# A change to a kernel

A Trainium2 kernel in Tile. Each change is traced through the code before it is run; then its result is given, and at the end why.

## The inputs

From the reference program:

~~~python
D_MODEL = 1024
BATCH = 1
SEQ = 1024
DEPTH = 2
N_META = 16
CHUNK = 64
N_PAD = (-N_META) % CHUNK
DN_HEADS = 4
DN_HEAD_DIM = 128
DN_WIDTH = DN_HEADS * DN_HEAD_DIM
SC_GROUPS = 4
SC_WIDTH = D_MODEL - DN_WIDTH
MIX_WIDTH = DN_WIDTH + SC_WIDTH
DN_CONV = 3
SC_CONV = 3
D_FF = ((-(-8 * D_MODEL // 3) + 255) // 256) * 256
RMS_EPS = 1e-6
L2_EPS = 1e-6
IN_SIZES = (3 * DN_WIDTH, DN_WIDTH, 2 * DN_HEADS, 2 * DN_HEADS, SC_WIDTH, SC_WIDTH, SC_WIDTH)
IN_WIDTH = 4 * DN_WIDTH + 4 * DN_HEADS + 3 * SC_WIDTH
kernel_name = "hymba_gdn_shortconv_encoder"
_drawn_inputs = setup_inputs
def setup_inputs(seed: int = 0) -> dict:
    key = jax.random.key(seed)
    ks = jax.random.split(key, 16)
    f32 = jnp.float32
    x = jax.random.normal(ks[0], (BATCH, SEQ, D_MODEL), f32)
    meta_tokens = jax.random.normal(ks[1], (N_META, D_MODEL), f32)
    norm1_w = 1.0 + 0.01 * jax.random.normal(ks[2], (DEPTH, D_MODEL), f32)
    w_in = jax.random.normal(ks[3], (DEPTH, D_MODEL, IN_WIDTH), f32) * D_MODEL ** -0.5
    conv_qkv_w = jax.random.normal(ks[4], (DEPTH, DN_CONV, 3 * DN_WIDTH), f32) * DN_CONV ** -0.5
    a_log = jnp.log(jax.random.uniform(ks[5], (DEPTH, 2, DN_HEADS), f32, minval=1.0, maxval=16.0))
    dt = jnp.exp(jax.random.uniform(ks[6], (DEPTH, 2, DN_HEADS), f32,
                                    minval=math.log(1e-3), maxval=math.log(1e-1)))
    dt_bias = dt + jnp.log(-jnp.expm1(-dt))
    dn_norm_w = 1.0 + 0.01 * jax.random.normal(ks[7], (DEPTH, DN_HEAD_DIM), f32)
    sc_conv_w = jax.random.normal(ks[8], (DEPTH, SC_CONV, SC_WIDTH), f32) * SC_CONV ** -0.5
    w_out = jax.random.normal(ks[9], (DEPTH, MIX_WIDTH, D_MODEL), f32) * MIX_WIDTH ** -0.5
    norm2_w = 1.0 + 0.01 * jax.random.normal(ks[10], (DEPTH, D_MODEL), f32)
    w_gate_up = jax.random.normal(ks[11], (DEPTH, D_MODEL, 2 * D_FF), f32) * D_MODEL ** -0.5
    w_down = jax.random.normal(ks[12], (DEPTH, D_FF, D_MODEL), f32) * D_FF ** -0.5
    final_norm_w = 1.0 + 0.01 * jax.random.normal(ks[13], (D_MODEL,), f32)
    return {"x": x, "meta_tokens": meta_tokens, "norm1_w": norm1_w, "w_in": w_in,
            "conv_qkv_w": conv_qkv_w, "a_log": a_log, "dt_bias": dt_bias,
            "dn_norm_w": dn_norm_w, "sc_conv_w": sc_conv_w, "w_out": w_out,
            "norm2_w": norm2_w, "w_gate_up": w_gate_up, "w_down": w_down,
            "final_norm_w": final_norm_w}
def setup_inputs(seed=0):
    import zlib
    import numpy as np
    out = dict(_drawn_inputs(seed))
    spreads = {}
    factors = {'meta_tokens': 2.865,
     'norm1_w': 3.116,
     'dn_norm_w': 8.0,
     'norm2_w': 6.153,
     'final_norm_w': 5.486}
    for name, (base, spread) in spreads.items():
        noise = np.random.default_rng([zlib.crc32(name.encode()), seed]).standard_normal(out[name].shape)
        drawn = base * np.exp(spread * noise) if base else spread * noise
        out[name] = __import__('jax').numpy.asarray(drawn.astype(out[name].dtype))
    for name, factor in factors.items():
        out[name] = (out[name] * factor).astype(out[name].dtype)
    return out
~~~

## The kernel

This version passes the check below. Parts that the changes do not touch are left out, as marked.

~~~python
from contextlib import ExitStack
import concourse.bass as bass
import concourse.tile as tile
from concourse import mybir
from concourse._compat import with_exitstack
F32 = mybir.dt.float32
F32R = mybir.dt.float32r
BF16 = mybir.dt.bfloat16
AF = mybir.ActivationFunctionType
ALU = mybir.AluOpType
DEPTH = 2
D = 1024
KT = 8
NMETA = 16
L = 1040
H = 4
HD = 128
FT = 22
EPS = 1e-6
NEG = -1e30
C_ID, C_UT, C_LT, C_NF, C_NB, C_SEL, C_SEL2, C_MISC = 0, 128, 256, 384, 512, 640, 704, 720
C_W = 724
P_L = 65
P_N1, P_N2, P_CV, P_SC, P_DN = 0, 8, 16, 52, 64
P_W = 2 * P_L + 8
FULL = [(0, 348), (348, 694), (694, 1040)]
TAIL = [(16, 528), (528, 1040)]
FIN = [(16, 528), (528, 784), (784, 1040)]
GROUPS = [list(range(0, 6)), list(range(6, 12)), list(range(12, 17)), list(range(17, 22))]
@with_exitstack
def trunk(ctx: ExitStack, tc: tile.TileContext, xT, w_in, w_ba, w_out, w_gu, w_dn,
          par_d, alog_d, dtb_d, cst_d, eye_d, out):
    nc = tc.nc
    sb = ctx.enter_context(tc.tile_pool(name="sb", bufs=1))
    wp = ctx.enter_context(tc.tile_pool(name="wp", bufs=3))
    dram = ctx.enter_context(tc.tile_pool(name="dram", bufs=1, space=bass.MemoryType.DRAM))
    psacc = ctx.enter_context(tc.tile_pool(name="psacc", bufs=3, space=bass.MemoryType.PSUM))
    psa = ctx.enter_context(tc.tile_pool(name="psa", bufs=5, space=bass.MemoryType.PSUM))
    cnt = [0]
    def nm(p):
        cnt[0] += 1
        return f"{p}_{cnt[0]}"
    def big(tag, dt=F32):
        return sb.tile([128, 4, L], dt, tag=tag, name=nm(tag))
    def row(tag, dt=F32, bufs=1):
        return sb.tile([128, L], dt, tag=tag, bufs=bufs, name=nm(tag))
    def t2k(tag):
        return sb.tile([128, 4, 128], F32, tag="ck2", bufs=5, name=nm(tag))
    def c4k(tag="c"):
        return sb.tile([128, L], F32, tag="c", bufs=2, name=nm(tag))
    def pa(p=128):
        return psa.tile([128, 512], F32, tag="a", name=nm("pa"))
    def pacc():
        return psacc.tile([128, 512], F32, tag="acc", name=nm("acc"))
    def at_prio(p):
        tc.cur_priority = p
    mm = nc.tensor.matmul
    act = nc.scalar.activation
    tt = nc.vector.tensor_tensor
    stt = nc.vector.scalar_tensor_tensor
    ts = nc.vector.tensor_scalar
    ptt = nc.gpsimd.tensor_tensor
    dma = nc.sync.dma_start
    ident = sb.tile([128, 128], F32, name="ident")
    utri = sb.tile([128, 128], F32, name="utri")
    ltri = sb.tile([128, 128], F32, name="ltri")
    sel = sb.tile([128, 8, 8], F32, name="sel")
    sel2 = sb.tile([32, 16], F32, name="sel2")
    misc = sb.tile([128, 4], F32, name="misc")
    par = sb.tile([128, P_W], F32, name="par")
# ... lines 71 to 78 left out
    ones = sb.tile([128, 128], F32, name="ones")
    nc.vector.memset(ones, 1.0)
    epsc = sb.tile([128, 1], F32, name="epsc")
    nc.vector.memset(epsc, EPS)
    onec = sb.tile([128, 1], F32, name="onec")
    nc.vector.memset(onec, 1.0)
    identb = sb.tile([128, 128], BF16, name="identb")
    negm = [sb.tile([128, 128], BF16, name="negf"), sb.tile([128, 128], BF16, name="negb")]
    ctmp = c4k()
    dma(ctmp[:, 0:256], cst_d[:, C_NF:C_NF + 256])
    nc.vector.tensor_copy(identb, ident)
    nc.vector.tensor_copy(negm[0], ctmp[:, 0:128])
    nc.vector.tensor_copy(negm[1], ctmp[:, 128:256])
    alog = sb.tile([128, 2, 8], F32, name="alog")
    dtb = sb.tile([128, 2, 8], F32, name="dtb")
    dma(alog, alog_d.partition_broadcast(128))
    dma(dtb, dtb_d.partition_broadcast(128))
    def wload(src, nk, m=128):
        res = []
        for k0 in range(0, nk, 4):
            kk = min(4, nk - k0)
            raw = wp.tile([128, 4, 128], F32, tag="raw", bufs=2, name=nm("raw"))
            hi = wp.tile([128, 4, 128], F32R, tag="whi", name=nm("whi"))
            lo = wp.tile([128, 4, 128], F32R, tag="wlo", name=nm("wlo"))
            dma(raw[:, 0:kk, :], src[:, k0:k0 + kk, :])
            act(out=hi[:, 0:kk, :], in_=raw[:, 0:kk, :], func=AF.Copy)
            ptt(out=lo[:, 0:kk, :], in0=raw[:, 0:kk, :], in1=hi[:, 0:kk, :].bitcast(F32), op=ALU.subtract)
            for k in range(kk):
                res.append((hi[:, k, :], lo[:, k, :]))
        return res
    def dense(ws, xs, chunks, evac, pool=None):
        for (n0, n1) in chunks:
            n = n1 - n0
            ps = (pool or pacc)()
            K = len(xs)
            for k in range(K):
                (wh, wl), (xh, xl) = ws[k], xs[k]
                mm(ps[:, :n], wh, xh[:, n0:n1], start=(k == 0), stop=False)
                mm(ps[:, :n], wh, xl[:, n0:n1], start=False, stop=False)
                mm(ps[:, :n], wl, xh[:, n0:n1], start=False, stop=(k == K - 1))
            evac(ps[:, :n], n0, n1)
    def split_scaled(h, wcol, xh, xl):
        act(out=xh, in_=h, func=AF.Copy, scale=wcol)
        stt(out=xl, in0=h, scalar=wcol, in1=xh.bitcast(F32), op0=ALU.mult, op1=ALU.subtract)
    def add_sq(h, ss, first):
        if first:
            act(out=ss, in_=h, func=AF.Square)
        else:
            sq = c4k("sq")[:, 0:h.shape[1]]
            act(out=sq, in_=h, func=AF.Square)
            tt(out=ss, in0=ss, in1=sq, op=ALU.add)
    def finish_rstd(ss, chunks):
        for (n0, n1) in chunks:
            n = n1 - n0
            ps = pa()
            mm(ps[:, :n], ones, ss[:, n0:n1], start=True, stop=True)
            act(out=ss[:, n0:n1], in_=ps[:, :n], func=AF.Sqrt, scale=1.0 / D, bias=epsc)
            nc.vector.reciprocal(out=ss[:, n0:n1], in_=ss[:, n0:n1])
    S = [(("a0", "a1", "a2"), "a3"), (("b0", "b1", "b2"), "b3")]
    def new_x(tags):
        (t0, t1, t2), r = tags
        A, B, C = big(t0, F32R), big(t1, F32R), big(t2, F32R)
        R = [row(r, F32R, 4) for _ in range(4)]
        return [(A[:, k, :], B[:, k, :]) for k in range(4)] + [(C[:, k, :], R[k]) for k in range(4)]
    x = new_x(S[0])
    h0 = [big(S[1][0][0]), big(S[1][0][1])]
    ss = row("rstd")
    hv = [h0[m // 4][:, m % 4, :] for m in range(KT)]
    pre = {i: wload(w_in[0, i], KT) for i in range(1)}
    for m in range(KT):
        dma(hv[m], xT[m])
        split_scaled(hv[m], par[:, P_N1 + m:P_N1 + m + 1], *x[m])
    for m in range(KT):
        add_sq(hv[m], ss, m == 0)
    finish_rstd(ss, FULL)
    hsrc = xT
    for l in range(DEPTH):
        last = l == DEPTH - 1
        X, Y = S[l % 2], S[1 - l % 2]
        pcol = lambda c: par[:, l * P_L + c:l * P_L + c + 1]
        rstd = ss
        base = tc.cur_priority
        def inproj(i, evac, pool=None):
            ws = pre.pop(i) if i in pre else wload(w_in[l, i], KT)
            dense(ws, x, FULL, evac, pool)
        def to_row(t):
            def f(ps, n0, n1):
                tt(out=t[:, n0:n1], in0=ps, in1=rstd[:, n0:n1], op=ALU.mult)
            return f
        def trow():
            return row(Y[1], F32, 4)
        def conv(src, dst, wc):
            act(out=dst, in_=src, func=AF.Copy, scale=pcol(wc + 1))
            stt(out=dst[:, 1:L], in0=src[:, 0:L - 1], scalar=pcol(wc), in1=dst[:, 1:L], op0=ALU.mult, op1=ALU.add)
            stt(out=dst[:, 0:L - 1], in0=src[:, 1:L], scalar=pcol(wc + 2), in1=dst[:, 0:L - 1], op0=ALU.mult, op1=ALU.add)
        szd = dram.tile([4, 128, L], F32, name=nm("szd"))
        yd = dram.tile([4, 128, L], F32, name=nm("yd"))
        vkd = dram.tile([9, 128, 2, 512], F32, name=nm("vkd"))
        aqd = dram.tile([9, 2, 128, 2, 512], F32, name=nm("aqd"))
        rnd = dram.tile([8, L], F32, name=nm("rnd"))
        od = dram.tile([9, 128, 512], F32, name=nm("od"))
        hd = dram.tile([KT, 128, L], F32, name=nm("hd"))
        m0d = dram.tile([2, 2, 4, 16, 16], F32, name=nm("m0d"))
        kq = {"q": big(Y[0][1]), "k": big(Y[0][0])}
        QT, KTt = kq["q"], kq["k"]
        l2 = [pa() for _ in FULL]
        for i in range(8):
            t = trow()
            inproj(i, to_row(t), pa if l == 0 and i == 1 else None)
            dst = (QT if i < 4 else KTt)[:, i % 4, :]
            conv(t, dst, P_CV + 3 * i)
            act(out=dst, in_=dst, func=AF.Silu)
            sq = c4k("sq")
            act(out=sq, in_=dst, func=AF.Square)
            for j, (n0, n1) in enumerate(FULL):
                mm(l2[j][0:8, :n1 - n0], sel[:, i, :], sq[:, n0:n1], start=(i == 0), stop=(i == 7), skip_group_check=True)
        r8 = c4k("r8")[0:8]
        for j, (n0, n1) in enumerate(FULL):
            act(out=r8[:, n0:n1], in_=l2[j][0:8, :n1 - n0], func=AF.Sqrt, scale=l2scale, bias=l2bias)
        nc.vector.reciprocal(out=r8, in_=r8)
        dma(rnd, r8)
        for i in range(4):
            t = trow()
            inproj(8 + i, to_row(t))
            v = trow()
# ... lines 204 to 226 left out
        wr = wp.tile([128, 4, 128], F32, tag="raw", bufs=2, name=nm("war"))[:, 0, :].rearrange("p (k m) -> p k m", k=8)
        wb = wp.tile([128, 4, 128], F32R, tag="whi", name=nm("wba"))[:, 0:2, :].rearrange("p a (b m) -> p (a b) m", m=32)
        dma(wr, w_ba[l])
        act(out=wb[:, :, 0:16], in_=wr, func=AF.Copy)
        tt(out=wb[:, :, 16:32], in0=wr, in1=wb[:, :, 0:16].bitcast(F32), op=ALU.subtract)
        bat = c4k("bat")
        for (n0, n1) in FULL:
# ... lines 234 to 242 left out
        def small(n):
            return sb.tile([128, 2, 9, 4], F32, tag=n, name=nm(n))
        def fl(t):
            return t.rearrange("p a b c -> p (a b c)")
# ... lines 247 to 261 left out
        tt(out=sv[1], in0=sv[1], in1=sv[2], op=ALU.mult)
        tt(out=sv[2], in0=sv[1], in1=sv[1], op=ALU.mult)
# ... lines 264 to 283 left out
        tt(out=fl(bkd), in0=psG[:, 72:144], in1=fl(negG), op=ALU.add)
        act(out=fl(bkd), in_=fl(bkd), func=AF.Exp)
        tt(out=fl(bkd), in0=fl(bkd), in1=fl(beta), op=ALU.mult)
# ... lines 287 to 308 left out
        Pd = [sb.tile([128, 4 * L], F32, tag=f"P{d}", name=nm("P")) for d in range(2)]
        Pv = [p[:, 0:4096].rearrange("p (q i) -> p q i", i=128) for p in Pd]
        at0 = [sb.tile([16, 4, 16], F32, tag=f"at0{d}", name=nm("at0")) for d in range(2)]
        P0 = [sb.tile([16, 4, 16], F32, tag=f"P0{d}", name=nm("P0")) for d in range(2)]
        qd0 = sb.tile([128, 4, 16], F32, tag="qd0", name=nm("qd0"))
        dirs0 = [0] if last else [0, 1]
        mts = sb.tile([128, 4 * L], F32, tag=Y[0][2], name=nm("mt"))[0:4, 0:1536].rearrange("p (d w a b) -> p d w a b", d=2, w=3, a=16)
        for c in range(9):
            n = 16 if c == 0 else 128
            s0 = 0 if c == 0 else 16 + 128 * (c - 1)
            ps = pa()
            for h in range(H):
                nc.tensor.transpose(ps[0:n, h * 128:(h + 1) * 128], KTt[:, h, s0:s0 + n], ident)
            kt = t2k("kt")
            act(out=kt[0:n].rearrange("p a b -> p (a b)"), in_=ps[0:n], func=AF.Copy)
            dma(vkd[c, 0:n, 1, :], kt[0:n].rearrange("p a b -> p (a b)"))
            kqp = [pa(), pa()]
            for h in range(H):
                o = (h % 2) * 256
                mm(kqp[h // 2][0:n, o:o + n], KTt[:, h, s0:s0 + n], KTt[:, h, s0:s0 + n], start=True, stop=True)
                mm(kqp[h // 2][0:n, o + 128:o + 128 + n], KTt[:, h, s0:s0 + n], QT[:, h, s0:s0 + n], start=True, stop=True)
            for d in (dirs0 if c == 0 else (0, 1)):
                tri = (utri, ltri)[d]
                gr = pa().rearrange("p (h i) -> p h i", h=4)
                for h in range(H):
                    mm(gr[:, h, 0:n], g[0:n, d, c, h:h + 1].to_broadcast([n, 128]), tri[0:n, 0:n], start=(h == 0), stop=True, skip_group_check=True)
                aq = c4k("aq")
                at = aq[:, 0:512].rearrange("p (h i) -> p h i", h=4)
                qd = aq[:, 512:1024].rearrange("p (h i) -> p h i", h=4)
                if c > 0 or d == 1:
                    eg = t2k("eg")
                    act(out=eg[:, :, 0:n], in_=gr[:, :, 0:n], func=AF.Exp)
                    tt(out=qd0 if c == 0 else qd, in0=QT[:, :, s0:s0 + n], in1=eg[:, :, 0:n], op=ALU.mult)
                mm(gr[0:n, :, 0:n], identb[0:n, 0:n], negm[d][0:n, 0:n].unsqueeze(1).to_broadcast([n, 4, n]), start=False, stop=True, skip_group_check=True)
                dt_ = t2k("dt")
                for h in range(H):
                    act(out=dt_[0:n, h, 0:n], in_=gr[0:n, h, 0:n], func=AF.Exp, bias=negG[0:n, d, c, h:h + 1])
                for j in range(2):
                    qk = kqp[j].rearrange("p (a b i) -> p a b i", a=2, b=2)[0:n, :, 1, 0:n]
# ... lines 348 to 355 left out
                else:
                    Wm, Zm, Tm = (mts[:, d, w] for w in range(3))
                    dma(m0d[d, 0].rearrange("h j i -> j h i"), P0[d])
                    dma(Wm, m0d[d, 0])
                    dma(Zm, eye_d[0:4, :, :][:, 0:16, 0:16])
                    for s in (range(15, 0, -1) if d == 0 else range(0, 15)):
                        r0, r1, a0, a1 = (0, s, s, 16) if d == 0 else (s + 1, 16, 0, s + 1)
                        sh = [4, r1 - r0, a1 - a0]
                        ptt(out=Tm[:, r0:r1, a0:a1], in0=Wm[:, r0:r1, s:s + 1].to_broadcast(sh), in1=Zm[:, s:s + 1, a0:a1].to_broadcast(sh), op=ALU.mult)
                        ptt(out=Zm[:, r0:r1, a0:a1], in0=Zm[:, r0:r1, a0:a1], in1=Tm[:, r0:r1, a0:a1], op=ALU.subtract)
                    dma(m0d[d, 1], Zm)
                    dma(P0[d], m0d[d, 1].rearrange("h j i -> j h i"))
        Z0 = P0
        for d in range(2):
            tmp = big(Y[0][2])
            W = tmp[:, 0, 0:1024].rearrange("p (a b) -> p a b", a=32)
            Tm = tmp[:, 1, 0:1024].rearrange("p (a b) -> p a b", a=32)
            Xi = tmp[:, 2, 0:1024].rearrange("p (a b) -> p a b", a=32)
            XB = tmp[:, 3, 0:1024].rearrange("p (q c) -> p q c", q=32)
            P_ = Pv[d]
            B = [slice(32 * b, 32 * b + 32) for b in range(4)]
            dma(Xi, eye_d)
            for b in range(4):
                nc.vector.transpose(out=W[B[b]], in_=P_[B[b], :, B[b]].rearrange("p q i -> p i q"))
            for j in (range(0, 31) if d == 0 else range(31, 0, -1)):
                i0, i1, a0, a1 = (j + 1, 32, 0, j + 1) if d == 0 else (0, j, j, 32)
                sh = [128, i1 - i0, a1 - a0]
                tt(out=Tm[:, i0:i1, a0:a1], in0=W[:, i0:i1, j:j + 1].to_broadcast(sh), in1=Xi[:, j:j + 1, a0:a1].to_broadcast(sh), op=ALU.mult)
                tt(out=Xi[:, i0:i1, a0:a1], in0=Xi[:, i0:i1, a0:a1], in1=Tm[:, i0:i1, a0:a1], op=ALU.subtract)
            for b in range(4):
                nc.vector.transpose(out=P_[B[b], :, B[b]].rearrange("p q i -> p i q"), in_=Xi[B[b]])
                nc.vector.transpose(out=XB[B[b]].rearrange("p q c -> p c q"), in_=Xi[B[b]].rearrange("p i c -> p c i"))
            pairs = [(0, 1), (2, 3)] if d == 0 else [(3, 2), (1, 0)]
            QS = tmp[:, 2, 0:1024].rearrange("p (q c) -> p q c", q=32)
            X64 = tmp[:, 0:2, :].rearrange("p a b -> p (a b)")[:, 0:2048].rearrange("p (q c) -> p q c", q=32)
            for pi, (f, s) in enumerate(pairs):
                for qh in range(2):
                    qs = slice(16 * qh, 16 * qh + 16)
                    ps = pa().rearrange("p (q c) -> p q c", c=32)
                    for q in range(16):
                        mm(ps[B[s], q, :], P_[B[f], 16 * qh + q, B[s]], XB[B[f], 16 * qh + q, :], start=True, stop=True)
                    act(out=QS[B[s], qs, :], in_=ps[B[s]], func=AF.Copy, scale=-1.0)
                    ps = pa().rearrange("p (q c) -> p q c", c=32)
                    for q in range(16):
                        mm(ps[B[f], q, :], QS[B[s], 16 * qh + q, :], P_[B[s], 16 * qh + q, B[s]], start=True, stop=True)
# ... lines 401 to 410 left out
            F_, S_ = (slice(0, 64), slice(64, 128)) if d == 0 else (slice(64, 128), slice(0, 64))
            for qh in range(4):
                qs = slice(8 * qh, 8 * qh + 8)
                ps = pa().rearrange("p (q c) -> p q c", c=64)
                for q in range(8):
                    mm(ps[S_, q, :], P_[F_, 8 * qh + q, S_], X64[F_, 8 * qh + q, :], start=True, stop=True)
                act(out=X64[S_, qs, :], in_=ps[S_], func=AF.Copy, scale=-1.0)
                ps = pa().rearrange("p (q c) -> p q c", c=64)
                for q in range(8):
                    mm(ps[F_, q, :], X64[S_, 8 * qh + q, :], P_[S_, 8 * qh + q, S_], start=True, stop=True)
                act(out=P_[F_, qs, S_], in_=ps[F_], func=AF.Copy)
        O = big(Y[0][2])
        rec = sb.tile([128, 4 * L], F32, tag=Y[0][1], name=nm("rec"))
        St = [t2k("S") for _ in range(2)]
        done = set()
        def v4(t, p=128):
            return t[0:p].rearrange("p (h e) -> p h e", h=4)
        def scan_step(d, c, first, final):
            n = 16 if c == 0 else 128
            s0 = 0 if c == 0 else 16 + 128 * (c - 1)
            base = d * 2048
            V, K, A, Qd = (rec[:, base + 512 * i:base + 512 * i + 512].rearrange("p (h e) -> p h e", h=4) for i in range(4))
            dma(V[0:n].rearrange("p h e -> p (h e)"), vkd[c, 0:n, 0, :])
            if not final:
# ... lines 435 to 443 left out
                Zs = [Z0[d][:, h, :] for h in range(4)]
                As = [at0[d][:, h, :] for h in range(4)]
                Qs = [qd0[:, h, :] for h in range(4)]
            if first:
                r = V
            else:
                ks = v4(pa())
                for h in range(H):
                    mm(ks[0:n, h, :], KTt[:, h, s0:s0 + n], St[d][:, h, :], start=True, stop=True)
                r = t2k("r")
                for h in range(H):
                    stt(out=r[0:n, h, :], in0=ks[0:n, h, :], scalar=negE[0:n, d, c, h:h + 1], in1=V[0:n, h, :], op0=ALU.mult, op1=ALU.add)
            vr = v4(pa())
            for h in range(H):
                mm(vr[0:n, h, :], Zs[h], r[0:n, h, :], start=True, stop=True)
            vv = c4k("vv")
            vn, vs = v4(vv[:, 0:512]), v4(vv[:, 512:1024])
            need_o = not (c == 0 and d == 0)
            for h in range(H):
                if not final:
                    act(out=vs[0:n, h, :], in_=vr[0:n, h, :], func=AF.Copy, scale=bkd[0:n, d, c, h:h + 1])
            if need_o:
                for h in range(H):
                    act(out=vn[0:n, h, :], in_=vr[0:n, h, :], func=AF.Copy, scale=beta[0:n, d, c, h:h + 1])
            if not final:
                su = v4(pa())
                for h in range(H):
                    mm(su[:, h, :], K[0:n, h, :], vs[0:n, h, :], start=True, stop=True)
            extra = None
            if c == 0 and d == 1:
                vr2 = v4(pa())
                for h in range(H):
                    mm(vr2[0:n, h, :], Z0[0][:, h, :], V[0:n, h, :], start=True, stop=True)
                extra = v4(vv[:, 512:1024])
                for h in range(H):
                    act(out=extra[0:n, h, :], in_=vr2[0:n, h, :], func=AF.Copy, scale=beta[0:n, 0, 0, h:h + 1])
            if need_o:
                po = v4(pa())
                for h in range(H):
                    if not first:
                        mm(po[0:n, h, :], Qs[h], St[d][:, h, :], start=True, stop=False, skip_group_check=True)
                    mm(po[0:n, h, :], As[h], vn[0:n, h, :], start=first, stop=extra is None, skip_group_check=True)
                    if extra is not None:
                        mm(po[0:n, h, :], at0[0][:, h, :], extra[0:n, h, :], start=False, stop=True, skip_group_check=True)
            if not final:
                for h in range(H):
                    if first:
                        nc.vector.tensor_copy(St[d][:, h, :], su[:, h, :])
                    else:
                        stt(out=St[d][:, h, :], in0=St[d][:, h, :], scalar=gl[:, d, c, h:h + 1], in1=su[:, h, :], op0=ALU.mult, op1=ALU.add)
            if need_o:
                pof = po[0:n].rearrange("p h e -> p (h e)")
                if c > 0 and c not in done:
                    done.add(c)
                    o = t2k("o")
                    act(out=o.rearrange("p h e -> p (h e)"), in_=pof, func=AF.Copy)
                    dma(od[c], o.rearrange("p h e -> p (h e)"))
                else:
                    finalize(c, n, s0, po, pof)
        def finalize(c, n, s0, po, pof):
            tb = trow()
            o = tb[0:n, 0:512].rearrange("p (h e) -> p h e", h=4)
            sz = tb[:, 512:1024].rearrange("p (h e) -> p h e", h=4)[:, :, 0:n]
            dma(sz, szd[:, :, s0:s0 + n].rearrange("m p t -> p m t"))
            if c > 0:
                dma(tb[0:n, 0:512], od[c])
                tt(out=tb[0:n, 0:512], in0=pof, in1=tb[0:n, 0:512], op=ALU.add)
            else:
                nc.vector.tensor_copy(tb[0:n, 0:512], pof)
            st = sb.tile([128, 4], F32, tag="st", bufs=2, name=nm("st"))
            for h in range(H):
                act(out=po[0:n, h, :], in_=o[:, h, :], func=AF.Square, accum_out=st[0:n, h:h + 1])
            act(out=st[0:n], in_=st[0:n], func=AF.Sqrt, scale=1.0 / HD, bias=epsc[0:n])
            nc.vector.reciprocal(out=st[0:n], in_=st[0:n])
            tt(out=o, in0=o, in1=st[0:n].unsqueeze(2).to_broadcast([n, 4, 128]), op=ALU.mult)
            pt = v4(pa())
            for h in range(H):
                nc.tensor.transpose(pt[:, h, 0:n], o[:, h, :], ident[0:n, 0:n])
            tt(out=O[:, :, s0:s0 + n], in0=pt[:, :, 0:n], in1=sz, op=ALU.mult)
        for s in range(9):
            scan_step(0, s, s == 0, s == 8)
            if s < 8 or not last:
                scan_step(1, 8 - s, s == 0, s == (7 if last else 8))
        main = tc.cur_priority
        at_prio(base + 2000000)
        chunks = TAIL if last else FULL
        hb = [big(X[0][0]), big(X[0][1])]
        hr = [hb[m // 4][:, m % 4, :] for m in range(KT)]
        t0 = 16 if last else 0
        yh = big(X[0][2], F32R)
        ys = []
        for i in range(4):
            t = trow()
            dma(t, yd[i])
            yl = row(X[1], F32R, 4)
            act(out=yh[:, i, :], in_=t, func=AF.Copy)
            ptt(out=yl, in0=t, in1=yh[:, i, :].bitcast(F32), op=ALU.subtract)
            ys.append((yh[:, i, :], yl))
        def add_h(m):
            def f(ps, n0, n1):
                tt(out=hr[m][:, n0:n1], in0=ps, in1=hr[m][:, n0:n1], op=ALU.add)
            return f
        for m in range(KT):
            dma(hr[m][:, t0:L], hsrc[m][:, t0:L])
            dense(wload(w_out[l, m, :, 4:8, :], 4), ys, chunks, add_h(m))
        at_prio(main)
        oh, ol = (sb.tile([128, 4, L], F32R, tag=f"P{d}", name=nm("o")) for d in range(2))
        for (n0, n1) in chunks[1:] + chunks[:1]:
            for h in range(H):
                act(out=oh[:, h, n0:n1], in_=O[:, h, n0:n1], func=AF.Copy)
                tt(out=ol[:, h, n0:n1], in0=O[:, h, n0:n1], in1=oh[:, h, n0:n1].bitcast(F32), op=ALU.subtract)
        os_ = [(oh[:, h, :], ol[:, h, :]) for h in range(H)]
        at_prio(base + 3000000)
        x2 = new_x(Y)
        ss = row("rstd")
        for m in range(KT):
            dense(wload(w_out[l, m, :, 0:4, :], 4), os_, chunks, add_h(m))
            cut = lambda t: t[:, t0:L]
            split_scaled(cut(hr[m]), pcol(P_N2 + m), cut(x2[m][0]), cut(x2[m][1]))
            add_sq(cut(hr[m]), cut(ss), m == 0)
        finish_rstd(ss, chunks)
        rstd2 = ss
        ah, al = (sb.tile([128, 4, L], F32R, tag=f"P{d}", name=nm("a")) for d in range(2))
        ax = big(X[0][2], F32R)
        slots = [(ah[:, i, :], al[:, i, :]) for i in range(4)] + [(ax[:, i, :], ax[:, 2 + i, :]) for i in range(2)]
        def frow():
            return row(X[1], F32, 4)
        for gi, grp in enumerate(GROUPS):
            for fi, f in enumerate(grp):
                t = frow()
                def ev_g(ps, n0, n1):
                    tt(out=t[:, n0:n1], in0=ps, in1=rstd2[:, n0:n1], op=ALU.mult)
                dense(wload(w_gu[l, f, 0], KT), x2, chunks, ev_g)
                act(out=t[:, t0:L], in_=t[:, t0:L], func=AF.Silu)
                ptt(out=t[:, t0:L], in0=t[:, t0:L], in1=rstd2[:, t0:L], op=ALU.mult)
                u = frow()
                def ev_u(ps, n0, n1):
                    tt(out=u[:, n0:n1], in0=ps, in1=t[:, n0:n1], op=ALU.mult)
                    a_h, a_l = slots[fi]
                    act(out=a_h[:, n0:n1], in_=u[:, n0:n1], func=AF.Copy)
                    tt(out=a_l[:, n0:n1], in0=u[:, n0:n1], in1=a_h[:, n0:n1].bitcast(F32), op=ALU.subtract)
                dense(wload(w_gu[l, f, 1], KT), x2, chunks, ev_u)
            lastg = gi == len(GROUPS) - 1
            if lastg:
                ss = row("rstd")
                if not last:
                    x = new_x(Y)
            wd = lambda m: wload(w_dn[l, m, :, grp[0]:grp[-1] + 1, :], len(grp))
            sl = slots[:len(grp)]
            if not (last and lastg):
                for m in range(KT):
                    dense(wd(m), sl, chunks, add_h(m))
                    if lastg:
                        split_scaled(hr[m], par[:, (l + 1) * P_L + P_N1 + m:(l + 1) * P_L + P_N1 + m + 1], *x[m])
                        dma(hd[m], hr[m])
                        add_sq(hr[m], ss, m == 0)
            else:
                for (n0, n1) in FIN:
                    for m in range(KT):
                        dense(wd(m), sl, [(n0, n1)], add_h(m))
                        add_sq(hr[m][:, n0:n1], ss[:, n0:n1], m == 0)
                        act(out=hr[m][:, n0:n1], in_=hr[m][:, n0:n1], func=AF.Copy, scale=par[:, 2 * P_L + m:2 * P_L + m + 1])
                    finish_rstd(ss, [(n0, n1)])
                    for m in range(KT):
                        (tt if m % 2 == 0 else ptt)(out=hr[m][:, n0:n1], in0=hr[m][:, n0:n1], in1=ss[:, n0:n1], op=ALU.mult)
                        dma(out[m][:, n0 - 16:n1 - 16], hr[m][:, n0:n1])
        if not last:
            finish_rstd(ss, FULL)
        hsrc = hd
_NAMES = ["xT", "w_in", "w_ba", "w_out", "w_gu", "w_dn", "par", "alog", "dtb", "cst", "eye"]
def layout(**inp):
    import numpy as np
    f = lambda n: np.asarray(inp[n], dtype=None)
    a = {}
    h = np.concatenate([f("meta_tokens"), f("x")[0]], axis=0)
    a["xT"] = np.ascontiguousarray(h.T).reshape(8, 128, L)
    def tiles(w, kt):
        d, k, m = w.shape
        return np.ascontiguousarray(w.reshape(d, kt, 128, m // 128, 128).transpose(0, 3, 2, 1, 4))
# ... lines 623 to 629 left out
    a["w_out"] = tiles(f("w_out"), 8)
    gu = tiles(f("w_gate_up"), 8)
    a["w_gu"] = np.ascontiguousarray(gu.reshape(DEPTH, 2, FT, 128, 8, 128).transpose(0, 2, 1, 3, 4, 5))
    a["w_dn"] = tiles(f("w_down"), FT)
# ... lines 634 to 663 left out
def kernel(**inputs):
# ... lines 665 to 670 left out
    for name in _NAMES:
        arrays[f"in_{name}"] = lay[name]
        args.append(nc.dram_tensor(f"in_{name}", lay[name].shape, mybir.dt.from_np(lay[name].dtype), kind="ExternalInput").ap())
    args.append(nc.dram_tensor("out_0", (8, 128, 1024), F32, kind="ExternalOutput").ap())
# ... lines 675 to 680 left out
~~~

## The check

Each version is built for the chip and then run in the instruction-level simulator with its race detector on. The run must end, and the outputs must be finite and agree with the reference within bounds. A version can fail by a data race, a semaphore race, a deadlock, NaN or inf, wrong values, a read of memory that it has not written, or a refusal by the build. The simulator fills memory that was never written with NaN and refuses most reads of bytes that still belong to an earlier tile. Tile gives a tile its slot at its first write; tiles of one tag take their slots in the order in which the code first writes them, while other ready work may be reordered; a deadlock over slots is found when the kernel is built.

## Change 1, to the kernel above

~~~diff
--- before.py
+++ after.py
@@ -34,8 +34,7 @@
     sb = ctx.enter_context(tc.tile_pool(name="sb", bufs=1))
     wp = ctx.enter_context(tc.tile_pool(name="wp", bufs=3))
     dram = ctx.enter_context(tc.tile_pool(name="dram", bufs=1, space=bass.MemoryType.DRAM))
-    psacc = ctx.enter_context(tc.tile_pool(name="psacc", bufs=3, space=bass.MemoryType.PSUM))
-    psa = ctx.enter_context(tc.tile_pool(name="psa", bufs=5, space=bass.MemoryType.PSUM))
+    psp = ctx.enter_context(tc.tile_pool(name="psp", bufs=2, space=bass.MemoryType.PSUM))
     cnt = [0]
     def nm(p):
         cnt[0] += 1
@@ -48,10 +47,16 @@
         return sb.tile([128, 4, 128], F32, tag="ck2", bufs=5, name=nm(tag))
     def c4k(tag="c"):
         return sb.tile([128, L], F32, tag="c", bufs=2, name=nm(tag))
-    def pa(p=128):
-        return psa.tile([128, 512], F32, tag="a", name=nm("pa"))
+    def bank(tag):
+        return psp.tile([128, 512], F32, tag=tag, name=nm("p" + tag))
+    def pa():
+        return bank("a")
+    turn = [0]
     def pacc():
-        return psacc.tile([128, 512], F32, tag="acc", name=nm("acc"))
+        return bank("acc")
+    def pwide():
+        turn[0] += 1
+        return bank(("acc", "f")[turn[0] % 2])
     def at_prio(p):
         tc.cur_priority = p
     mm = nc.tensor.matmul
@@ -93,16 +98,19 @@
     dtb = sb.tile([128, 2, 8], F32, name="dtb")
     dma(alog, alog_d.partition_broadcast(128))
     dma(dtb, dtb_d.partition_broadcast(128))
-    def wload(src, nk, m=128):
+    def wsplit(src, hi, lo):
+        kk = src.shape[1]
+        raw = wp.tile([128, 4, 128], F32, tag="raw", bufs=2, name=nm("raw"))
+        dma(raw[:, 0:kk, :], src)
+        act(out=hi, in_=raw[:, 0:kk, :], func=AF.Copy)
+        ptt(out=lo, in0=raw[:, 0:kk, :], in1=hi.bitcast(F32), op=ALU.subtract)
+    def wload(src, nk):
         res = []
         for k0 in range(0, nk, 4):
             kk = min(4, nk - k0)
-            raw = wp.tile([128, 4, 128], F32, tag="raw", bufs=2, name=nm("raw"))
             hi = wp.tile([128, 4, 128], F32R, tag="whi", name=nm("whi"))
             lo = wp.tile([128, 4, 128], F32R, tag="wlo", name=nm("wlo"))
-            dma(raw[:, 0:kk, :], src[:, k0:k0 + kk, :])
-            act(out=hi[:, 0:kk, :], in_=raw[:, 0:kk, :], func=AF.Copy)
-            ptt(out=lo[:, 0:kk, :], in0=raw[:, 0:kk, :], in1=hi[:, 0:kk, :].bitcast(F32), op=ALU.subtract)
+            wsplit(src[:, k0:k0 + kk, :], hi[:, 0:kk, :], lo[:, 0:kk, :])
             for k in range(kk):
                 res.append((hi[:, k, :], lo[:, k, :]))
         return res
@@ -138,7 +146,7 @@
     def new_x(tags):
         (t0, t1, t2), r = tags
         A, B, C = big(t0, F32R), big(t1, F32R), big(t2, F32R)
-        R = [row(r, F32R, 4) for _ in range(4)]
+        R = [row(r, F32R, 3) for _ in range(3)] + [row(r + "f", F32R)]
         return [(A[:, k, :], B[:, k, :]) for k in range(4)] + [(C[:, k, :], R[k]) for k in range(4)]
     x = new_x(S[0])
     h0 = [big(S[1][0][0]), big(S[1][0][1])]
@@ -166,7 +174,7 @@
                 tt(out=t[:, n0:n1], in0=ps, in1=rstd[:, n0:n1], op=ALU.mult)
             return f
         def trow():
-            return row(Y[1], F32, 4)
+            return row(Y[1], F32, 3)
         def conv(src, dst, wc):
             act(out=dst, in_=src, func=AF.Copy, scale=pcol(wc + 1))
             stt(out=dst[:, 1:L], in0=src[:, 0:L - 1], scalar=pcol(wc), in1=dst[:, 1:L], op0=ALU.mult, op1=ALU.add)
@@ -181,10 +189,10 @@
         m0d = dram.tile([2, 2, 4, 16, 16], F32, name=nm("m0d"))
         kq = {"q": big(Y[0][1]), "k": big(Y[0][0])}
         QT, KTt = kq["q"], kq["k"]
-        l2 = [pa() for _ in FULL]
+        l2 = [bank("f"), bank("f"), bank("b")]
         for i in range(8):
             t = trow()
-            inproj(i, to_row(t), pa if l == 0 and i == 1 else None)
+            inproj(i, to_row(t), pwide if l == 0 and i < 2 else None)
             dst = (QT if i < 4 else KTt)[:, i % 4, :]
             conv(t, dst, P_CV + 3 * i)
             act(out=dst, in_=dst, func=AF.Silu)
@@ -322,14 +330,14 @@
             kt = t2k("kt")
             act(out=kt[0:n].rearrange("p a b -> p (a b)"), in_=ps[0:n], func=AF.Copy)
             dma(vkd[c, 0:n, 1, :], kt[0:n].rearrange("p a b -> p (a b)"))
-            kqp = [pa(), pa()]
+            kqp = [bank("f"), bank("f")]
             for h in range(H):
                 o = (h % 2) * 256
                 mm(kqp[h // 2][0:n, o:o + n], KTt[:, h, s0:s0 + n], KTt[:, h, s0:s0 + n], start=True, stop=True)
                 mm(kqp[h // 2][0:n, o + 128:o + 128 + n], KTt[:, h, s0:s0 + n], QT[:, h, s0:s0 + n], start=True, stop=True)
             for d in (dirs0 if c == 0 else (0, 1)):
                 tri = (utri, ltri)[d]
-                gr = pa().rearrange("p (h i) -> p h i", h=4)
+                gr = bank("b").rearrange("p (h i) -> p h i", h=4)
                 for h in range(H):
                     mm(gr[:, h, 0:n], g[0:n, d, c, h:h + 1].to_broadcast([n, 128]), tri[0:n, 0:n], start=(h == 0), stop=True, skip_group_check=True)
                 aq = c4k("aq")
@@ -366,8 +374,12 @@
                     dma(m0d[d, 1], Zm)
                     dma(P0[d], m0d[d, 1].rearrange("h j i -> j h i"))
         Z0 = P0
+        top = tc.cur_priority
         for d in range(2):
-            tmp = big(Y[0][2])
+            if d == 1:
+                at_prio(top + 100000)
+            itt = (tt, ptt)[d]
+            tmp = big(Y[0][2 - d])
             W = tmp[:, 0, 0:1024].rearrange("p (a b) -> p a b", a=32)
             Tm = tmp[:, 1, 0:1024].rearrange("p (a b) -> p a b", a=32)
             Xi = tmp[:, 2, 0:1024].rearrange("p (a b) -> p a b", a=32)
@@ -380,8 +392,8 @@
             for j in (range(0, 31) if d == 0 else range(31, 0, -1)):
                 i0, i1, a0, a1 = (j + 1, 32, 0, j + 1) if d == 0 else (0, j, j, 32)
                 sh = [128, i1 - i0, a1 - a0]
-                tt(out=Tm[:, i0:i1, a0:a1], in0=W[:, i0:i1, j:j + 1].to_broadcast(sh), in1=Xi[:, j:j + 1, a0:a1].to_broadcast(sh), op=ALU.mult)
-                tt(out=Xi[:, i0:i1, a0:a1], in0=Xi[:, i0:i1, a0:a1], in1=Tm[:, i0:i1, a0:a1], op=ALU.subtract)
+                itt(out=Tm[:, i0:i1, a0:a1], in0=W[:, i0:i1, j:j + 1].to_broadcast(sh), in1=Xi[:, j:j + 1, a0:a1].to_broadcast(sh), op=ALU.mult)
+                itt(out=Xi[:, i0:i1, a0:a1], in0=Xi[:, i0:i1, a0:a1], in1=Tm[:, i0:i1, a0:a1], op=ALU.subtract)
             for b in range(4):
                 nc.vector.transpose(out=P_[B[b], :, B[b]].rearrange("p q i -> p i q"), in_=Xi[B[b]])
                 nc.vector.transpose(out=XB[B[b]].rearrange("p q c -> p c q"), in_=Xi[B[b]].rearrange("p i c -> p c i"))
@@ -419,9 +431,14 @@
                 for q in range(8):
                     mm(ps[F_, q, :], X64[S_, 8 * qh + q, :], P_[S_, 8 * qh + q, S_], start=True, stop=True)
                 act(out=P_[F_, qs, S_], in_=ps[F_], func=AF.Copy)
-        O = big(Y[0][2])
-        rec = sb.tile([128, 4 * L], F32, tag=Y[0][1], name=nm("rec"))
+        at_prio(top + 50000)
+        rec = sb.tile([128, 4 * L], F32, tag=Y[0][2], name=nm("rec"))
+        O = big(Y[0][1])
         St = [t2k("S") for _ in range(2)]
+        vvs = [c4k("vv") for _ in range(2)]
+        bk = [[bank("f"), bank("f")], [bank("b"), bank("b")]]
+        fin = row(Y[1] + "f")
+        nfin = [0]
         done = set()
         def v4(t, p=128):
             return t[0:p].rearrange("p (h e) -> p h e", h=4)
@@ -444,20 +461,21 @@
                 Zs = [Z0[d][:, h, :] for h in range(4)]
                 As = [at0[d][:, h, :] for h in range(4)]
                 Qs = [qd0[:, h, :] for h in range(4)]
+            b0, b1 = (v4(t) for t in bk[d])
+            vv = vvs[d]
+            vn, vs = v4(vv[:, 0:512]), v4(vv[:, 512:1024])
             if first:
                 r = V
             else:
-                ks = v4(pa())
+                ks = b0
                 for h in range(H):
                     mm(ks[0:n, h, :], KTt[:, h, s0:s0 + n], St[d][:, h, :], start=True, stop=True)
-                r = t2k("r")
+                r = vn
                 for h in range(H):
                     stt(out=r[0:n, h, :], in0=ks[0:n, h, :], scalar=negE[0:n, d, c, h:h + 1], in1=V[0:n, h, :], op0=ALU.mult, op1=ALU.add)
-            vr = v4(pa())
+            vr = b1
             for h in range(H):
                 mm(vr[0:n, h, :], Zs[h], r[0:n, h, :], start=True, stop=True)
-            vv = c4k("vv")
-            vn, vs = v4(vv[:, 0:512]), v4(vv[:, 512:1024])
             need_o = not (c == 0 and d == 0)
             for h in range(H):
                 if not final:
@@ -466,19 +484,19 @@
                 for h in range(H):
                     act(out=vn[0:n, h, :], in_=vr[0:n, h, :], func=AF.Copy, scale=beta[0:n, d, c, h:h + 1])
             if not final:
-                su = v4(pa())
+                su = b0
                 for h in range(H):
                     mm(su[:, h, :], K[0:n, h, :], vs[0:n, h, :], start=True, stop=True)
             extra = None
             if c == 0 and d == 1:
-                vr2 = v4(pa())
+                vr2 = b0
                 for h in range(H):
                     mm(vr2[0:n, h, :], Z0[0][:, h, :], V[0:n, h, :], start=True, stop=True)
                 extra = v4(vv[:, 512:1024])
                 for h in range(H):
                     act(out=extra[0:n, h, :], in_=vr2[0:n, h, :], func=AF.Copy, scale=beta[0:n, 0, 0, h:h + 1])
             if need_o:
-                po = v4(pa())
+                po = b1
                 for h in range(H):
                     if not first:
                         mm(po[0:n, h, :], Qs[h], St[d][:, h, :], start=True, stop=False, skip_group_check=True)
@@ -501,25 +519,26 @@
                 else:
                     finalize(c, n, s0, po, pof)
         def finalize(c, n, s0, po, pof):
-            tb = trow()
-            o = tb[0:n, 0:512].rearrange("p (h e) -> p h e", h=4)
-            sz = tb[:, 512:1024].rearrange("p (h e) -> p h e", h=4)[:, :, 0:n]
+            ob = fin[:, 512 * (nfin[0] % 2):512 * (nfin[0] % 2) + 512]
+            nfin[0] += 1
+            o = ob[0:n].rearrange("p (h e) -> p h e", h=4)
+            sz = O[:, :, s0:s0 + n]
             dma(sz, szd[:, :, s0:s0 + n].rearrange("m p t -> p m t"))
             if c > 0:
-                dma(tb[0:n, 0:512], od[c])
-                tt(out=tb[0:n, 0:512], in0=pof, in1=tb[0:n, 0:512], op=ALU.add)
+                dma(ob[0:n], od[c])
+                tt(out=ob[0:n], in0=pof, in1=ob[0:n], op=ALU.add)
             else:
-                nc.vector.tensor_copy(tb[0:n, 0:512], pof)
+                nc.vector.tensor_copy(ob[0:n], pof)
+            pt = v4(pa())
             st = sb.tile([128, 4], F32, tag="st", bufs=2, name=nm("st"))
             for h in range(H):
-                act(out=po[0:n, h, :], in_=o[:, h, :], func=AF.Square, accum_out=st[0:n, h:h + 1])
+                act(out=pt[0:n, h, :], in_=o[:, h, :], func=AF.Square, accum_out=st[0:n, h:h + 1])
             act(out=st[0:n], in_=st[0:n], func=AF.Sqrt, scale=1.0 / HD, bias=epsc[0:n])
             nc.vector.reciprocal(out=st[0:n], in_=st[0:n])
             tt(out=o, in0=o, in1=st[0:n].unsqueeze(2).to_broadcast([n, 4, 128]), op=ALU.mult)
-            pt = v4(pa())
             for h in range(H):
                 nc.tensor.transpose(pt[:, h, 0:n], o[:, h, :], ident[0:n, 0:n])
-            tt(out=O[:, :, s0:s0 + n], in0=pt[:, :, 0:n], in1=sz, op=ALU.mult)
+            tt(out=sz, in0=pt[:, :, 0:n], in1=sz, op=ALU.mult)
         for s in range(9):
             scan_step(0, s, s == 0, s == 8)
             if s < 8 or not last:
@@ -535,7 +554,7 @@
         for i in range(4):
             t = trow()
             dma(t, yd[i])
-            yl = row(X[1], F32R, 4)
+            yl = row(X[1], F32R, 3) if i < 3 else row(X[1] + "f", F32R)
             act(out=yh[:, i, :], in_=t, func=AF.Copy)
             ptt(out=yl, in0=t, in1=yh[:, i, :].bitcast(F32), op=ALU.subtract)
             ys.append((yh[:, i, :], yl))
@@ -557,7 +576,7 @@
         x2 = new_x(Y)
         ss = row("rstd")
         for m in range(KT):
-            dense(wload(w_out[l, m, :, 0:4, :], 4), os_, chunks, add_h(m))
+            dense(wload(w_out[l, m, :, 0:4, :], 4), os_, chunks, add_h(m), pwide)
             cut = lambda t: t[:, t0:L]
             split_scaled(cut(hr[m]), pcol(P_N2 + m), cut(x2[m][0]), cut(x2[m][1]))
             add_sq(cut(hr[m]), cut(ss), m == 0)
@@ -567,13 +586,13 @@
         ax = big(X[0][2], F32R)
         slots = [(ah[:, i, :], al[:, i, :]) for i in range(4)] + [(ax[:, i, :], ax[:, 2 + i, :]) for i in range(2)]
         def frow():
-            return row(X[1], F32, 4)
+            return row(X[1], F32, 3)
         for gi, grp in enumerate(GROUPS):
             for fi, f in enumerate(grp):
                 t = frow()
                 def ev_g(ps, n0, n1):
                     tt(out=t[:, n0:n1], in0=ps, in1=rstd2[:, n0:n1], op=ALU.mult)
-                dense(wload(w_gu[l, f, 0], KT), x2, chunks, ev_g)
+                dense(wload(w_gu[l, f, 0], KT), x2, chunks, ev_g, pwide)
                 act(out=t[:, t0:L], in_=t[:, t0:L], func=AF.Silu)
                 ptt(out=t[:, t0:L], in0=t[:, t0:L], in1=rstd2[:, t0:L], op=ALU.mult)
                 u = frow()
@@ -582,7 +601,7 @@
                     a_h, a_l = slots[fi]
                     act(out=a_h[:, n0:n1], in_=u[:, n0:n1], func=AF.Copy)
                     tt(out=a_l[:, n0:n1], in0=u[:, n0:n1], in1=a_h[:, n0:n1].bitcast(F32), op=ALU.subtract)
-                dense(wload(w_gu[l, f, 1], KT), x2, chunks, ev_u)
+                dense(wload(w_gu[l, f, 1], KT), x2, chunks, ev_u, pwide)
             lastg = gi == len(GROUPS) - 1
             if lastg:
                 ss = row("rstd")
@@ -592,15 +611,27 @@
             sl = slots[:len(grp)]
             if not (last and lastg):
                 for m in range(KT):
-                    dense(wd(m), sl, chunks, add_h(m))
+                    dense(wd(m), sl, chunks, add_h(m), pwide)
                     if lastg:
                         split_scaled(hr[m], par[:, (l + 1) * P_L + P_N1 + m:(l + 1) * P_L + P_N1 + m + 1], *x[m])
                         dma(hd[m], hr[m])
                         add_sq(hr[m], ss, m == 0)
             else:
+                kk = len(grp)
+                wr = [big(Y[0][i], F32R).rearrange("p a b -> p (a b)")[:, 0:4096].rearrange("p (k m) -> p k m", m=128) for i in range(3)]
+                wds = []
+                for m in range(KT):
+                    o_ = (m if m < 6 else m - 6) * kk
+                    hi = wr[0 if m < 6 else 2][:, o_:o_ + kk]
+                    o_ += 0 if m < 6 else 2 * kk
+                    lo = wr[1 if m < 6 else 2][:, o_:o_ + kk]
+                    for k0 in range(0, kk, 4):
+                        k1 = min(k0 + 4, kk)
+                        wsplit(w_dn[l, m, :, grp[0] + k0:grp[0] + k1, :], hi[:, k0:k1], lo[:, k0:k1])
+                    wds.append([(hi[:, k], lo[:, k]) for k in range(kk)])
                 for (n0, n1) in FIN:
                     for m in range(KT):
-                        dense(wd(m), sl, [(n0, n1)], add_h(m))
+                        dense(wds[m], sl, [(n0, n1)], add_h(m), pwide)
                         add_sq(hr[m][:, n0:n1], ss[:, n0:n1], m == 0)
                         act(out=hr[m][:, n0:n1], in_=hr[m][:, n0:n1], func=AF.Copy, scale=par[:, 2 * P_L + m:2 * P_L + m + 1])
                     finish_rstd(ss, [(n0, n1)])
~~~

### Trace

1. The diff, hunk by hunk.
- Pools: `psacc` (3) and `psa` (5) become `psp` with `bufs=2`. The tags are "a", "acc", "f" and "b". `pwide` alternates `("acc", "f")[turn[0] % 2]`.
- `wsplit` is factored out of `wload`; tags "raw", "whi", "wlo".
- `new_x`, `trow`, `frow`, `yl`: 4 row slots become 3, plus one slot under tag r+"f".
- `l2` becomes `[bank("f"), bank("f"), bank("b")]`. `inproj` takes `pwide` for `l == 0 and i < 2`.
- `kqp` takes tag "f" and `gr` takes tag "b".
- Inverse: d=1 gets tag `Y[0][1]`, its elimination on `ptt`, and a moved priority.
- Scan: `rec` and `O` swap tags. `vvs`, `bk` and `fin` are allocated once, and `r` becomes `vn`.
- `finalize`: `fin` halves, `sz` inside `O`, squares into `pt`.
- `pwide` for the later dense calls; the final `w_dn` weights are kept in `wr`.

2. PSUM space. Four tags of two slots make 8 banks. Each tile is [128, 512] fp32, 2 KiB per partition, one bank. The Trainium skill's page on PSUM gives 8 banks, so it fits exactly.

3. `wsplit` issues the same DMA, ACT copy and Pool subtraction, and `hi`, `lo` arrive already sliced to kk. The operands stay in SBUF, so Pool is legal. Row tags: 3+1 slots replace 4, so there is no growth. `trow` in layer 0 uses "b3" with 3 slots, and its rows are released as consumed.

4. First use of `pwide`, layer 0, i=0. FULL has three chunks, and `turn` goes 1, 2, 3. The tags are "f", "acc", "f". Both "f" tiles are evacuated by `to_row`, and each frees after that read. Nothing has written `l2` yet, so no slot belongs to it.

5. Still i=0: after conv, Silu and Square, `mm(l2[j][0:8, ...], ..., start=(i == 0), stop=(i == 7))` first writes `l2[0]` and `l2[1]` under "f", and `l2[2]` under "b". These take both "f" slots once the dense tiles of turns 1 and 3 are released. Their last reader is `act(out=r8[:, n0:n1], in_=l2[j][0:8, :n1 - n0], ...)`, after the i loop. Both slots are therefore held from i=0 to past i=7.

6. i=1: the condition `i < 2` still holds, and `turn` goes 4, 5, 6. The tags are "acc", "f", "acc". Where does turn 5, chunk (348, 694), get its slot? There are two "f" slots, held by `l2[0]` and `l2[1]`.

7. Could `l2[0]` be released first? Its release needs the r8 activation, which needs the i=1 matmul into it. That matmul reads `sq`, the square of `dst`. `dst` comes from `conv(t, dst, ...)` over all of `t`. `t[:, 348:694]` is written only by the evacuation of the turn-5 tile. The chain closes on itself: the turn-5 tile waits for `l2` release, and `l2` release waits for the turn-5 tile.

8. Could the turn-5 tile take its slot before `l2`? Its inputs `x` and the weights are ready early, so by readiness alone it might. But tiles of one tag are first written in code order, and the code writes `l2[0]` and `l2[1]` at i=0, before `inproj(1, ...)`. The order on "f" is turn 1, turn 3, `l2[0]`, `l2[1]`, turn 5. That removes the escape.

9. Does the old code have the same cycle? It had 5 slots in `psa`: three for `l2`, two left for the i=1 dense call, whose three chunks rotate through them. The new "f" tag leaves zero. The difference is in the count, not in the shape of the loop. For i=2 to 7 and for layer 1, `pacc` is used and "f" is not requested, so only i=1 closes the cycle.

10. Chunk loop: `kqp` needs both "f" slots and `gr` rotates over "b". Each tile's consumers come within its own trip, as far as printed (lines 348 to 355 are left out).

11. Inverse: tag `Y[0][1]` held `QT`. The last printed reads of `QT` are the kq matmuls and the qd multiply, both in the chunk loop. The d=1 `tmp` then takes the slot after that release. `ptt` works on SBUF fp32 tiles with broadcasts, and its output is SBUF. The transposes remain on VectorE. The Trainium skill's GPSIMD page warns that Pool instructions reading partitions another core wrote need a wait; these elementwise operations keep each partition in place, so that case does not arise.

12. Scan: `ks = b0` is read by the `stt` into `vn` before `su` overwrites b0. `vr = b1` is read into `vs` and `vn` before `po` writes b1. These are same-tile dependencies, which the framework tracks. `r = vn` is read by the vr matmuls before the ACT copy overwrites it. For c=0, d=1 the step is final, so `vs` is unused and `extra` may take its columns. `vr2` reuses b0 after `ks` was read. The lines loading K, A and Qd are left out.

13. `finalize`: `sz` is loaded into columns of `O` by DMA and then multiplied in place, so `O` is fully written for each c. The squares go into `pt[0:n]`, 4-byte PSUM writes from ScalarE, and the transposes then overwrite it. `fin` uses columns 0:512 and 512:1024, inside 1040.

14. Final weights: kk = 5. For m=0..5 the offsets reach 30 of 32 blocks. For m=6, 7 hi fills blocks 0..9 and lo fills 10..19 of `wr[2]`. No overlap. Their tags belong to `x2`, whose last reads are the last group's up projections, earlier in code.

15. Weighing. The later hunks show no fault in the printed lines. The cycle on tag "f" at layer 0, i=1 is certain under the code-order slot rule and is met while the kernel is being built, before any simulated value exists. The forecast is a deadlock over PSUM slots: turn 5 waits on `l2[0]` and `l2[1]`, which wait on turn 5.

Verdict before the run: it deadlocks (chance of passing: 7 in 100).

### Result

The version deadlocked.

~~~text
DeadlockException: Deadlock detected!
Tile a0_569_5262 (needed by I-5285, InstDMACopy from kernel.py::566) is waiting for a slot of tag 'a0' of pool 'sb' (bufs=1); all of that tag's slots are held by a0_2_98.
Tile a1_570_5263 (needed by I-5481, InstDMACopy from kernel.py::566) is waiting for a slot of tag 'a1' of pool 'sb' (bufs=1); all of that tag's slots are held by a1_3_99.
Tile whi_61_386 (needed by I-390, InstActivation from kernel.py::105) is waiting for a slot of tag 'whi' of pool 'wp' (bufs=3); all of that tag's slots are held by whi_47_280, whi_50_286, whi_58_380.
Tile raw_74_488 (needed by I-489, InstDMACopy from kernel.py::104) is waiting for a slot of tag 'raw' of pool 'wp' (bufs=2); all of that tag's slots are held by raw_63_388, raw_71_482.
Tile b1_513_4064 (needed by I-4065, InstDMACopy from kernel.py::389) is waiting for a slot of tag 'b1' of pool 'sb' (bufs=1); all of that tag's slots are held by b1_36_186.
Tile pf_54_318 (needed by I-319, InstMatmult from kernel.py::124) is waiting for a slot of tag 'f' of pool 'psp' (bufs=2); all of that tag's slots are held by pf_38_188, pf_39_189.
Tile pacc_66_444 (needed by I-445, InstMatmult from kernel.py::124) is waiting for a slot of tag 'acc' of pool 'psp' (bufs=2); all of that tag's slots are held by pacc_64_392, pacc_65_418.
If the tiles on a line above must be live at the same time, raise bufs= for their tag or give some of them another tag.
  line 706, in kernel: with tile.TileContext(nc) as tc:
~~~

## Trying a fix

Steps 5 to 9 found this fault. pf_54_318 waits for tag 'f' of pool 'psp' (bufs=2), held by pf_38_188 and pf_39_189, the two `l2` banks. `i < 2` set it off; the i=1 call must avoid "f", which `pacc` does through "acc".

~~~diff
--- before.py
+++ after.py
@@ -193,5 +193,5 @@
         for i in range(8):
             t = trow()
-            inproj(i, to_row(t), pwide if l == 0 and i < 2 else None)
+            inproj(i, to_row(t), pwide if l == 0 and i < 1 else None)
             dst = (QT if i < 4 else KTt)[:, i % 4, :]
             conv(t, dst, P_CV + 3 * i)
~~~

The order of first writes on "f" becomes turn 1, turn 3, `l2[0]`, `l2[1]`, and no dense tile asks for "f" until the `r8` activations have read `l2`. The i=1 chunks rotate over the two "acc" slots, each freed by its evacuation. No space is added. The other waiting tiles look like followers of the same stall. The risk left is a second fault that the deadlock hid, likely in left-out lines that use three row slots or the two "a" banks. Chance of passing: 85 in 100.

The patched version passed the check.

The pass confirms that this cycle and the build's deadlock are gone; the patched version was not run on a chip. The patch cures the fault for the check. It gives up the `pwide` banks of i=1. "must avoid "f"" is too strong: `bank("a")` for `l2[1]` is another place, since it would leave turn 5 an "f" slot; that version was not run. That the other waiting tiles follow the stall is borne out, while the left-out lines named in the forecast were a guess at risk only.

## Why change 1 failed

The deciding rule is stated with the check: tiles of one tag are first written in the order in which the code writes them, so an early ready tile cannot pass two that stay live. Before the change `psa` had five slots, and with three held by `l2` two were left for the i=1 call. The patched call asks only for "acc", where no `l2` tile lives.

On a chip. The build stops while the instructions are being ordered, so no program exists and nothing reaches a chip.

The trace in hindsight. The trace's forecast was right. Steps 5 to 8 decided it and hold.

Step 13 is false in "`O` is fully written for each c": in the last layer `scan_step(1, 8 - s, ...)` stops at s=7 and `need_o` is off for c=0, d=0, so columns 0 to 15 of `O` are not written there. `TAIL` starts at 16, so the printed readers skip them.

Steps 10 and 12 rested partly on left-out lines, as both said. The patched version passed with those lines and the later hunks in place, though no run tested a hunk alone.

To carry over. When tiles move to new tags, count for each tag the tiles that stay live across a loop, and check that every tile of that tag which the code first writes after them, and on which their release depends, still finds a slot, since code order bars it from going ahead of them. Tiles first written before them, such as turns 1 and 3 here, need only be released in time.
